# A change to a kernel

A Trainium2 kernel in raw Bass. Each change is traced through the code before it is run; then its result is given, and at the end why.

## The inputs

From the reference program:

~~~python
D_MODEL = 1024
BATCH = 1
SEQ = 256
DEPTH = 2
CHUNK = 64
N_META = 16
N_MIXERS = 2
EPS = 1e-6
GLA_HEADS = 4
GLA_KEY = D_MODEL // 2
GLA_DK = GLA_KEY // GLA_HEADS
GLA_DV = D_MODEL // GLA_HEADS
GLA_GATE_RANK = 16
GLA_TAU = 16.0
GLA_IN = 2 * GLA_KEY + 2 * D_MODEL
ATT_HEADS = 8
ATT_HEAD_DIM = D_MODEL // ATT_HEADS
KV_LATENT = 256
IDX_HEADS = 8
IDX_DIM = 64
TOPK_MAX = 256
Q_BLOCK = 128
DSA_IN = ATT_HEADS * ATT_HEAD_DIM + KV_LATENT + IDX_HEADS * IDX_DIM + IDX_DIM + IDX_HEADS
REL_BUCKETS = 32
REL_MAX_DIST = 128
D_FF = -(-(8 * D_MODEL) // (3 * 256)) * 256
N_GLA = (DEPTH + 1) // 2
N_DSA = DEPTH // 2
PAD = Q_BLOCK - N_META
N_A_LAYERS = DEPTH // 2
N_B_LAYERS = DEPTH - N_A_LAYERS
RMS_EPS = 1e-6
GN_EPS = 1e-5
ROPE_THETA = 10000.0
MASK_VALUE = -1e30
RET_HEADS = 4
RET_QK_DIM = D_MODEL // RET_HEADS
RET_V_DIM = 2 * D_MODEL // RET_HEADS
RET_IN = 2 * RET_HEADS * RET_QK_DIM + 2 * RET_HEADS * RET_V_DIM
MLA_HEADS = 8
MLA_NOPE = 128
MLA_ROPE = 64
def setup_inputs(seed=0):
    out = dict(first_inputs(seed))
    for name, value in second_inputs(seed + 1).items():
        if name != "x":
            out[name + "_2"] = value
    return out
def setup_inputs(seed=0):
    import zlib
    import numpy as np
    out = dict(_drawn_inputs(seed))
    spreads = {}
    factors = {'dsa_g_kv': 3.716,
     'norm_mix_g_2': 4.569,
     'norm_ffn_g_2': 4.986,
     'ret_gn_g_2': 8.0,
     'mla_norm_kv_g_2': 8.0,
     'mla_kv_a_norm_g_2': 8.0,
     'mla_q_a_norm_g_2': 8.0,
     'final_g_2': 2.783}
    for name, (base, spread) in spreads.items():
        noise = np.random.default_rng([zlib.crc32(name.encode()), seed]).standard_normal(out[name].shape)
        drawn = base * np.exp(spread * noise) if base else spread * noise
        out[name] = __import__('jax').numpy.asarray(drawn.astype(out[name].dtype))
    for name, factor in factors.items():
        out[name] = (out[name] * factor).astype(out[name].dtype)
    return out
~~~

## The kernel

This version passes the check below. Parts that the changes do not touch are left out, as marked.

~~~python
from contextlib import ExitStack
import numpy as np
import concourse.bass as bass
from concourse import mybir
F32 = mybir.dt.float32
F32R = mybir.dt.float32r
ALU = mybir.AluOpType
ACT = mybir.ActivationFunctionType
AX = mybir.AxisListType.X
P = 128
T = 272
NM = 16
TQ = 256
D = 1024
KC = 8
# ... lines 16 to 20 left out
NRAW = 3
# ... lines 22 to 37 left out
C_ID, C_COSR, C_SINR, C_COSM, C_SINM, C_SCAN, C_END = 0, 128, 400, 672, 944, 1216, 1488
ROWS = [("norm_mix", 16), ("norm_ffn", 16), ("norm_final", 8), ("gla_g_out", 8), ("gla_b_a", 4),
# ... lines 40 to 44 left out
    def wait_ge(self, sem, v):
        if v > self.top.get(sem.name, 0):
            self.top[sem.name] = v
            self.e.wait_ge(sem, v)
class Banks:
# ... lines 50 to 53 left out
    def take(self, w, key, by, steps=1):
        n = len(self.by)
        if n >= 4:
            w.wait_ge(self.sems[self.by[n - 4]], self.value[n - 4])
        self.count[by] += steps
        self.at[key] = n
        self.by.append(by)
        self.value.append(self.count[by])
        return self.banks[n % 4]
    def bank(self, key):
        return self.banks[self.at[key] % 4]
    def full(self, key):
        return self.s_full, self.filled[key]
    def emptied(self, key):
        n = self.at[key]
        return self.sems[self.by[n]], self.value[n]
    def empties(self, key, by):
        n = self.at[key]
        self.next[by] += 1
        assert self.by[n] == by and self.value[n] == self.next[by], key
        return self.sems[by]
class Split:
    def __init__(self, pair, s_hi, s_lo, base=0):
        self.pair, self.hi, self.lo = pair, pair[:, 0], pair[:, 1]
        self.s_hi, self.s_lo, self.base = s_hi, s_lo, base
def build(nc, A, out):
    ctx = ExitStack()
    with ctx:
        def sb(name, shape, dt=F32):
            return ctx.enter_context(nc.sbuf_tensor(name, shape, dt))
        def sem(name):
            return ctx.enter_context(nc.semaphore(name))
        h = sb("h", [P, KC, T])
        xx = sb("xx", [P, 2, KC, T], F32R)
        aa = sb("aa", [P, 2, FC, T], F32R)
        xh, xl, ah, al = xx[:, 0], xx[:, 1], aa[:, 0], aa[:, 1]
# ... lines 90 to 92 left out
        cst = sb("cst", [P, C_END])
        gains = sb("gains", [P, P])
        ones = sb("ones", [P, P])
# ... lines 96 to 106 left out
        psum = [ctx.enter_context(nc.psum_tensor(f"ps{i}", [P, 512], F32)) for i in range(8)]
        biasd = nc.dram_tensor("bias_rows", (8, NR * (LB + 1)), F32, kind="Internal").ap()
        ident = cst[:, C_ID:C_ID + P]
        gcol, off = {}, 0
        for name, n in ROWS:
            gcol[name] = off
            off += n
        def G(c):
            return gains[:, c:c + 1]
# ... lines 116 to 131 left out
        g_O = ar(KC, T)
        g_stage = arena[:, 0:3 * D].rearrange("p (a b) -> p a b", a=3)
        g_square = arena[:, ar.at:ar.at + D]
        g_diag = arena[:, ar.at + D:ar.at + D + 3 * P]
        g_S = [ar(5, 256) for _ in range(3)]
        grow = ar(P)
# ... lines 138 to 141 left out
        g_kept = [g_kf[:, c, :] for c in range(4)] + [ar(T) for _ in range(2)]
# ... lines 143 to 151 left out
        d_KT = ar(KC, T)
# ... lines 153 to 157 left out
        d_bias = ar(KC, NE)
        d_pt = [ar(5, P) for _ in range(2)]
        d_q = [ar(TQ) for _ in range(3)]
# ... lines 161 to 169 left out
        r_dk = [ar(DW) for _ in range(2)]
        r_sc = [ar(DW) for _ in range(2)]
# ... lines 172 to 176 left out
        m_q = [ar(TQ) for _ in range(3)]
        m_qr = ar(4, TQ)
        m_KT = ar(KC, T)
# ... lines 180 to 192 left out
        e_hg = ar(KC, TQ)
        e_res = ar(4, 512)
        e_fac = ar(2)
        rows = []
        for name, n in ROWS:
            src = A[name]
            src = src.rearrange("a (k n) -> (a k) n" if len(src.shape) == 2 else "(k n) -> k n", n=P)
            rows.append((gcol[name], n, src))
        slabs = []
        def wslab(W, r0, kc, c0, cols=256):
            src = W[r0 * P:(r0 + kc) * P, c0:c0 + cols].rearrange("(k p) n -> p k n", p=P)
# ... lines 204 to 207 left out
            slabs.append(([(view, src)], units))
# ... lines 209 to 213 left out
        def head_slab(W):
            def view(r):
                return r[:, 0:2048].rearrange("p (a d) -> p a d", a=16)
            src = W.rearrange("h (c p) d -> p (h c) d", p=P)
            slabs.append(([(view, src)],
                          [(lambda r, j=j: view(r)[:, 8 * j:8 * j + 8, :], 8) for j in range(2)]))
        def kvb_slab(W, c0):
            def view(r):
                return r[:, 0:2048].rearrange("p (k n) -> p k n", k=4)
            src = W[:, c0:c0 + 512].rearrange("(k p) n -> p k n", p=P)
            slabs.append(([(view, src)],
# ... lines 225 to 325 left out
        def pieces(u):
            s, view, kc = units[u]
            src = view(raw[s % NRAW])
            if kc == "pad":
                return [(src, slice(0, src.shape[2]))]
            if kc == "heads":
                return [(src[:, g], slice(32 * g, 32 * g + 32)) for g in range(4)]
            return [(src, slice(0, P))]
        PADS = [u for u in range(NU) if units[u][2] == "pad"]
        s_mm, s_ax = sem("s_mm"), sem("s_ax")
        s_dyl, s_myl, s_dout, s_mout = sem("s_dyl"), sem("s_myl"), sem("s_dout"), sem("s_mout")
        lin = Banks(psum[0:4], s_mm, {"D": sem("s_lin_dve"), "A": sem("s_lin_act"), "do": s_dout, "mo": s_mout})
        aux = Banks(psum[4:8], s_ax, {"D": sem("s_aux_dve"), "A": sem("s_aux_act"), "d": s_dyl, "m": s_myl})
        s_raw = [sem(f"s_raw{i}") for i in range(NRAW)]
        s_hi, s_lo, s_pad = sem("s_hi"), sem("s_lo"), sem("s_pad")
        s_const, s_id, s_tab, s_row0, s_row, s_meta, s_mz, s_tsq, s_tr, s_diag, s_a2 = (
            sem(n) for n in ("s_const", "s_id", "s_tab", "s_row0", "s_row", "s_meta", "s_mz", "s_tsq", "s_tr", "s_diag",
                             "s_a2"))
        s_x = [sem(f"s_x{i}") for i in range(2)]
        s_gx = sem("s_gx")
        s_xh, s_xl, s_sq, s_ssq = ([sem(f"{n}{i}") for i in range(9)] for n in ("s_xh", "s_xl", "s_sq", "s_ssq"))
# ... lines 347 to 367 left out
        def norm_x(i):
            return Split(xx, s_xh[i], s_xl[i])
# ... lines 370 to 382 left out
        def _(e):
# ... lines 384 to 407 left out
            def chunk(key, by, x, n0, n1, k0=0, part=None, pair=False):
                ps = lin.take(w, key, by)
                product(ps, x, n0, n1, k0, True, True, part, pair)
                lin.filled[key] = n_mm
            def together(keys, x, n0, n1, between=None, pair=False):
                banks = [lin.take(w, key, "D") for key in keys]
# ... lines 414 to 417 left out
                for key, ps in zip(keys, banks):
                    product(ps, x, n0, n1, 6, False, True, range(6, KC), pair)
                    lin.filled[key] = n_mm
            def wide(stage, x, n0, parts, side=0):
                if side:
                    together([(stage, "o", k) for k in range(side)], x, n0, T)
                for j in range(4):
                    k0 = 0
                    for p in range(parts):
                        n = unit_n(min(len(unit_end), NU - 1))
                        for c in range(2):
# ... lines 429 to 431 left out
                            ps = lin.take(w, key, "D") if p == 0 else lin.bank(key)
# ... lines 433 to 435 left out
            def rows(stage, x, ks):
                nonlocal n_mm
                u = len(unit_end)
                for j in range(KC):
                    if ks[0] == 0 and j % 2 == 0:
                        lin.take(w, (stage, "sum", j // 2), stage + "o", 2)
                    ps = lin.bank((stage, "sum", j // 2))[:, (j % 2) * TQ:(j % 2) * TQ + TQ]
                    for q, k in enumerate(ks):
# ... lines 444 to 450 left out
                        i = e.matmul(ps, lo[:, j, :], x.hi[:, k, NM:T], start=False,
                                     stop=(k == KC - 1 and j % 2 == 1))
                    if j == KC - 1 or (ks[-1] == KC - 1 and j % 2 == 1):
# ... lines 454 to 457 left out
            def small(key, by):
                return aux.take(w, key, by)
# ... lines 460 to 464 left out
            def total(key, by, s_sum, v, buf, n):
                ps = small(key, by)
                w.wait_ge(s_const, 4)
                w.wait_ge(s_sum, v)
                done(e.matmul(ps[:, 0:n], ones[:, :], buf[:, 0:n], start=True, stop=True), key)
            def to_tokens(key, src, s_src, v):
                ps = small(key, "A")
                w.wait_ge(s_src, v)
                for g in range(3):
                    i = e.transpose(ps[:, g * P:(g + 1) * P], src[:, WIN[g]:WIN[g] + P], ident)
                done(i, key)
            def ffn(f, n0, between):
                x = norm_x(2 * f + 1)
                together([(f, "g", 0), (f, "g", 1)], x, n0, T, lambda: total(
                    ("n", 2 * f + 1), "A", s_ssq[2 * f + 1], 13, ssq[0], T - n0), f in PAIRED)
                for j in range(FC // 2):
                    for c in range(4):
                        key = (f, "gu"[c // 2], 2 * j + c % 2)
                        if j or c >= 2:
# ... lines 484 to 489 stand in the diff
            done(e.transpose(ps[:, 0:16], grow[0:16, :], ident[0:16, 0:16]), "gain0")
            for b, (s_in, v) in enumerate(((s_x[0], 16), (s_meta, 16), (s_x[1], 16))):
                w.wait_ge(s_in, v)
                if b == 1:
                    w.wait_ge(s_mz, 1)
# ... lines 495 to 501 stand in the diff
                        i.then_inc(s_mm, 1)
                        n_mm += 1
                        lin.filled[key] = n_mm
                    elif b == 2:
                        done(i, key)
            x = norm_x(0)
            def gate(c):
                key = ("z", c)
                ps = small(key, "D")
                w.wait_ge(s_a2, 16)
                w.wait_ge(*lin.emptied("a1"))
# ... lines 513 to 541 left out
            done(e.matmul(ps[:, 0:T], ones[:, :], g_diag[:, P - NM:3 * P], start=True, stop=True), ("n", 0))
            ps = small("gain1", "D")
            w.wait_ge(s_row, 16 * (len(ROWS) - 1))
            done(e.transpose(ps[:, 0:P], grow[:, :], ident), "gain1")
# ... lines 546 to 638 left out
            for t in range(13):
                if t < 8:
                    chunk(("dq", t), "D", x, NM, T)
                else:
                    rows("d", y_dsa, [t - 8])
# ... lines 644 to 651 left out
            rows("d", y_dsa, [5, 6, 7])
            def new_meta(t):
                if t >= 8 and t % 2 == 0 and t < 24:
                    k = (t - 8) // 2
                    ps = small(("meta", k), "A")
                    w.wait_ge(s_rstage, 16)
                    done(e.transpose(ps[:, 0:NM], r_stage[0:NM, k * P:(k + 1) * P], ident[0:NM, 0:NM]), ("meta", k))
# ... lines 659 to 700 left out
            def both_totals():
                ps = small("both", "D")
                w.wait_ge(s_const, 4)
                w.wait_ge(s_both, 8)
                done(e.matmul(ps[:, 0:T], ones[:, :], ssq[1][:, :], start=True, stop=True), "both")
# ... lines 706 to 761 left out
            for t in range(13):
                if t < 8:
                    chunk(("mn", t), "A", x_cq, NM, T)
                else:
                    rows("m", y_mla, [t - 8])
# ... lines 767 to 772 left out
            rows("m", y_mla, [5, 6, 7])
# ... lines 774 to 791 left out
            for j in range(4):
                for p in range(3):
                    for c in range(2):
                        key = (3, "o", 2 * j + c)
                        ps = lin.take(w, key, "D") if p == 0 else lin.bank(key)
# ... lines 797 to 802 left out
            ps = lin.take(w, "fac", "A")
            w.wait_ge(s_ssq[8], 13)
            for b in range(2):
                i = e.matmul(ps[:, b:b + 1], ssq[0][:, b * P:(b + 1) * P], ones[:, 0:1], start=True, stop=True)
# ... lines 807 to 810 left out
        def _(e):
            w = Seen(e)
            u = 0
            def hi():
                nonlocal u
                if u == NU:
                    return
                s = units[u][0]
                w.wait_ge(s_raw[s % NRAW], raw_full[s])
                if u >= NFIRST:
                    w.wait_ge(s_mm, unit_end[u - NFIRST])
                if u in PADS:
                    w.wait_ge(s_pad, 2 * PADS.index(u) + 2)
                for a, cols in pieces(u):
                    i = e.activation(unit_hi(u)[:, :, cols], a, ACT.Copy)
                i.then_inc(s_hi, 1)
                u += 1
            def x_hi(i, k, n0, g, ready):
                w.wait_ge(*ready)
                e.activation(xh[:, k, n0:T], h[:, k, n0:T], ACT.Copy, scale=g).then_inc(s_xh[i], 1)
# ... lines 831 to 841 left out
            def rows_h(s_done, i, g):
                hi()
                table(ACT.Sqrt)
                for k in range(KC):
# ... lines 846 to 848 left out
            def root(key, width, eps, dst):
                ps = aux.bank(key)
                w.wait_ge(*aux.full(key))
                w.wait_ge(s_const, 4)
                e.activation(dst, ps[:, 0:dst.shape[1]], ACT.Sqrt, bias=eps[:, :], scale=1.0 / width).then_inc(
                    aux.empties(key, "A"), 1)
            def to_tokens(key, dst, s_zero, v):
# ... lines 856 to 858 left out
                e.activation(dst[0:NM, 0, :], ps[0:NM, 0:P], ACT.Copy)
                e.activation(dst[:, 1:3, :], ps[:, P:3 * P].rearrange("p (a b) -> p a b", a=2), ACT.Copy).then_inc(
                    aux.empties(key, "A"), 1)
            def ffn(f, n0, between):
# ... lines 863 to 871 left out
                def y_hi(c):
                    w.wait_ge(s_prod, FC * f + c + 1)
                    e.activation(ah[:, c, n0:T], tmp[2 * c % 6][:, 0:n], ACT.Copy).then_inc(s_fh, 1)
                for j in range(FC // 2):
                    for t in range(4):
                        hi()
                        if j == 0 and t == 2:
                            root(("n", 2 * f + 1), float(D), eps6, rbc[:, n0:T])
                            table(ACT.Silu)
                            silu(0)
                        if (j == 0 and t == 3) or (j > 0 and t == 2):
                            silu(2 * j + 1)
                        if j > 0 and t == 1:
                            silu(2 * j)
                        if t == 3:
                            y_hi(2 * j)
                        if j > 0 and t == 0:
# ... lines 889 to 903 stand in the diff
                w.wait_ge(*ring.full(("x", k)))
                e.activation(xh[:, k, :], ring.bank(("x", k))[:, P - NM:3 * P], ACT.Copy,
                             scale=G(gcol["norm_mix"] + k)).then_inc(s_xh[0], 1)
            def h_first(k):
                w.wait_ge(s_xl[0], k + 1)
# ... lines 909 to 930 stand in the diff
            def gla_k(c):
                to_tokens(("gk", c), g_kdt[:, :, c * P:(c + 1) * P], s_gv0, 1)
            def gla_read(c):
                for v in range(2):
                    key = ("gO", c, v)
                    w.wait_ge(*aux.full(key))
                    e.activation(g_O[:, 2 * c + v, :], aux.bank(key)[:, 0:T], ACT.Copy).then_inc(aux.empties(key, "A"), 1)
            def gla_y_hi(k):
                w.wait_ge(s_gmul, k + 1)
                e.activation(ah[:, k, :], g_O[:, k, :], ACT.Copy).then_inc(s_gyh, 1)
            hi()
# ... lines 942 to 945 left out
            for c in range(4):
                hi()
                if c == 0:
# ... lines 949 to 951 left out
                    e.activation(g_zb, g_zb, ACT.Exp, scale=-1.0).then_inc(s_gact, 1)
                    w.wait_ge(s_gact, 2)
                    e.activation(g_zb, g_zb, ACT.Ln, bias=one[:, :]).then_inc(s_gact, 1)
                if c == 3:
                    w.wait_ge(s_gdve, 10)
                    e.activation(g_za, g_za, ACT.Exp, scale=-1.0 / 16).then_inc(s_gact, 1)
                    e.activation(g_et[:, :, 0:1], g_zb[:, :, NM - 1:NM], ACT.Exp, scale=1.0 / 16).then_inc(s_gact, 1)
                    e.activation(g_et[:, :, 1:5], g_zb[:, :, 79:T:64], ACT.Exp, scale=1.0 / 16).then_inc(s_gact, 1)
# ... lines 960 to 993 left out
            wide("g", 1, 1, 0, lambda k: G(gcol["norm_ffn"] + k))
            def bias_rows(t):
# ... lines 996 to 999 left out
                if t in (9, 10):
# ... lines 1001 to 1003 left out
                    e.activation(d_brow[:, a * T:a * T + T], aux.bank(key)[0:8, 0:T], ACT.Copy).then_inc(
# ... lines 1005 to 1010 left out
            wide(0, 3, 2, 0, lambda k: G(gcol["norm_mix"] + 8 + k))
            def index_head(hd):
# ... lines 1013 to 1016 left out
                e.activation(d_relu[hd % 3], aux.bank(key)[:, 0:NE], ACT.Relu, scale=0.125).then_inc(
                    aux.empties(key, "A"), 1)
            def weights_turned(stage, hd, pt):
# ... lines 1020 to 1023 left out
                e.activation(pt[:, 0:2, :], aux.bank(key)[:, 0:2 * P].rearrange("p (a n) -> p a n", n=P), ACT.Copy).then_inc(
                    aux.empties(key, "A"), 1)
            def y_hi(stage, hd, signal):
                key = (stage + "V", hd)
                w.wait_ge(*aux.full(key))
                e.activation(ah[:, hd, NM:T], aux.bank(key)[:, 0:TQ], ACT.Copy).then_inc(signal, 1)
# ... lines 1030 to 1035 left out
            for c in range(4):
# ... lines 1037 to 1043 left out
                if c == 3:
                    for k in range(2):
                        w.wait_ge(s_dc, k + 1)
                        e.activation(ah[:, 8 + k, :], d_cf[:, k, :], ACT.Copy).then_inc(s_dch, 1)
            for hd in range(8):
# ... lines 1049 to 1056 left out
                e.activation(d_KT[:, hd, :], lin.bank(key)[:, 0:T], ACT.Copy).then_inc(lin.empties(key, "A"), 1)
# ... lines 1058 to 1061 left out
            for hd in range(8):
# ... lines 1063 to 1069 left out
                e.activation(tmp[hd % 6][:, :], lin.bank(key)[:, 0:T], ACT.Copy).then_inc(lin.empties(key, "A"), 1)
                if hd >= 1:
                    dsa_v(hd - 1)
            for t in range(14):
# ... lines 1074 to 1082 left out
                if 0 <= hd < 8:
                    for b in range(2):
                        Eb = d_E[hd % 5][:, KEYS[b]]
                        w.wait_ge(s_dmax, 3 * hd + 3)
                        e.activation(Eb, Eb, ACT.Exp, bias=d_stat[:, 1, 2 * hd + b:2 * hd + b + 1], scale=1.0,
                                     accum_out=d_stat[:, 2, 2 * hd + b:2 * hd + b + 1]).then_inc(s_dexp, 1)
            rows_h(s_dout, 3, lambda k: G(gcol["norm_ffn"] + 8 + k))
            def new_meta(t):
# ... lines 1091 to 1094 left out
                if t >= 9 and t % 2 == 1 and t < 25:
                    k = (t - 9) // 2
                    key = ("meta", k)
                    w.wait_ge(*aux.full(key))
                    e.activation(h[:, k, 0:NM], aux.bank(key)[:, 0:NM], ACT.Copy).then_inc(aux.empties(key, "A"), 1)
            ffn(1, NM, new_meta)
            w.wait_ge(*lin.full((1, "u", FC - 1)))
            for k in range(KC):
                w.wait_ge(*aux.emptied(("meta", k)))
                e.activation(xh[:, k, 0:NM], h[:, k, 0:NM], ACT.Copy, scale=G(gcol["norm_mix_g_2"] + k)).then_inc(s_metah, 1)
            w.wait_ge(s_gx, 2)
            wide(1, 3, 4, NM, lambda k: gx[:, k:k + 1])
            def ret_v(c):
# ... lines 1108 to 1111 left out
                e.activation(dst[0:RSIZE[2], 2, :], ps[0:RSIZE[2], 2 * P:3 * P], ACT.Copy)
                e.activation(dst[:, 0:2, :], ps[:, 0:2 * P].rearrange("p (a b) -> p a b", a=2), ACT.Copy).then_inc(
                    aux.empties(key, "A"), 1)
            def ret_out(c):
                key = ("rO", c)
                w.wait_ge(*aux.full(key))
                e.activation(r_kq[:, OC[c], :], aux.bank(key)[:, 0:T], ACT.Copy).then_inc(aux.empties(key, "A"), 1)
            def ret_after(s):
                hd, r = s // 8 - 1, s % 8
                if 0 <= hd < 4:
# ... lines 1122 to 1127 left out
                    if r == 7:
# ... lines 1129 to 1131 left out
                        e.activation(tmp[0][:, :], aux.bank(key)[:, 0:T], ACT.Copy, scale=1.0 / 512.0).then_inc(
# ... lines 1133 to 1136 left out
            def ret_y_hi(c):
                w.wait_ge(s_rmul, c + 1)
                e.activation(ah[:, c, :], r_kq[:, OC[c], :], ACT.Copy).then_inc(s_ryh, 1)
            for s in range(32):
# ... lines 1141 to 1145 left out
                if s == 1:
                    w.wait_ge(s_jr, 2)
                    w.wait_ge(*aux.emptied("both"))
                    e.activation(rbc[:, :], rbc[:, :], ACT.Sqrt, scale=1.0 / D).then_inc(s_rms, 1)
# ... lines 1150 to 1168 left out
            wide("r", 2, 5, 0, lambda k: G(gcol["norm_ffn_g_2"] + k))
            ffn(2, 0, lambda t: None)
            wide(2, 3, 6, NM, lambda k: G(gcol["norm_mix_g_2"] + 8 + k))
# ... lines 1172 to 1174 left out
            w.wait_ge(*lin.full((2, "o", KC - 1)))
            for k in range(KC):
                w.wait_ge(*lin.emptied((2, "o", k)))
                e.activation(ah[:, k, :], h[:, k, :], ACT.Copy, scale=G(gcol["mla_norm_kv_g_2"] + k)).then_inc(s_xkh, 1)
# ... lines 1179 to 1183 left out
            for c in range(2, 6):
# ... lines 1185 to 1187 left out
                if c == 5:
                    for k in range(4):
                        w.wait_ge(s_ckn, k + 1)
                        e.activation(ah[:, 8 + k, :], m_ck[:, k, :], ACT.Copy).then_inc(s_xch, 1)
            for hd in range(8):
# ... lines 1193 to 1196 left out
                if hd == 5:
                    for k in range(6):
                        w.wait_ge(s_cqn, k + 1)
                        e.activation(ah[:, 12 + k, NM:T], m_cq[:, k, :], ACT.Copy).then_inc(s_xqh, 1)
                key = ("mK", hd)
                w.wait_ge(*lin.full(key))
                e.activation(m_KT[:, hd, :], lin.bank(key)[:, 0:T], ACT.Copy).then_inc(lin.empties(key, "A"), 1)
# ... lines 1204 to 1210 left out
                e.activation(tmp[4 + hd % 2][:, :], lin.bank(key)[:, 0:T], ACT.Copy).then_inc(lin.empties(key, "A"), 1)
# ... lines 1212 to 1216 left out
            for t in range(13):
# ... lines 1218 to 1223 left out
                if 0 <= hd < 8:
# ... lines 1225 to 1228 left out
                    for b in range(2):
                        i = e.activation(m_E[hd % 4][:, KEYS[b]], aux.bank(key)[:, KEYS[b]], ACT.Exp,
                                         bias=m_stat[:, 1, 2 * hd + b:2 * hd + b + 1], scale=192.0 ** -0.5,
                                         accum_out=m_stat[:, 2, 2 * hd + b:2 * hd + b + 1])
                    i.then_inc(aux.empties(key, "A"), 1)
                if t < 8:
# ... lines 1235 to 1238 left out
                    e.activation(m_q[t % 3], lin.bank(key)[:, 0:TQ], ACT.Copy).then_inc(lin.empties(key, "A"), 1)
            rows_h(s_mout, 7, lambda k: G(gcol["norm_ffn_g_2"] + 8 + k))
            ffn(3, NM, lambda t: None)
            table(ACT.Sqrt)
            for j in range(4):
                for p in range(3):
                    for c in range(2):
                        hi()
                        if p == 2:
                            k = 2 * j + c
                            w.wait_ge(*lin.emptied((3, "o", k)))
                            e.activation(e_hg[:, k, :], h[:, k, NM:T], ACT.Copy, scale=G(gcol["final_g_2"] + k)).then_inc(
                                s_hg, 1)
            w.wait_ge(*lin.full("fac"))
            e.activation(e_fac, lin.bank("fac")[:, 0:2], ACT.Sqrt, bias=eps6[:, :], scale=1.0 / D).then_inc(
                lin.empties("fac", "A"), 1)
            for b in range(2):
# ... lines 1256 to 1258 left out
                e.activation(e_res[:, b, :], aux.bank(key)[:, :], ACT.Copy, scale=e_fac[:, b:b + 1]).then_inc(
                    aux.empties(key, "A"), 1)
        @block.vector
        def _(e):
# ... lines 1263 to 1265 left out
            def lo():
                nonlocal u
                if u == NU:
                    return
                w.wait_ge(s_hi, u + 1)
                if u >= NUNIT:
                    w.wait_ge(s_mm, unit_end[u - NUNIT])
                for a, cols in pieces(u):
                    i = e.tensor_tensor(unit_lo(u)[:, :, cols], a, unit_hi(u)[:, :, cols].bitcast(F32), ALU.subtract)
                i.then_inc(s_lo, 1)
                u += 1
            def x_lo(i, k, n0, g):
                w.wait_ge(s_xh[i], k + 1)
                e.scalar_tensor_tensor(xl[:, k, n0:T], h[:, k, n0:T], g, xh[:, k, n0:T].bitcast(F32), ALU.mult,
                                       ALU.subtract).then_inc(s_xl[i], 1)
            def scaled(key, dst, n0=0):
                w.wait_ge(*lin.full(key))
                e.tensor_tensor(dst, lin.bank(key)[:, 0:T - n0], rbc[:, n0:T], ALU.mult).then_inc(lin.empties(key, "D"), 1)
# ... lines 1284 to 1300 left out
                    e.tensor_tensor(h[:, k, NM:T], h[:, k, NM:T], t, ALU.add).then_inc(lin.empties(key, "D"), 1)
# ... lines 1302 to 1308 left out
            def rows_h(stage, s_done, i, g):
                lo()
                for j in range(KC // 2):
# ... lines 1312 to 1324 left out
            def wide(stage, parts, i, n0, x0, sq0, g, also=None):
                for j in range(4):
                    for p in range(parts):
                        for c in range(2):
                            lo()
                            k = 2 * j + c
                            if p == parts - 1 and k < KC - 1:
# ... lines 1332 to 1346 left out
            def ffn(f, n0, between):
# ... lines 1348 to 1369 left out
                def y_lo(c):
                    w.wait_ge(s_fh, FC * f + c + 1)
                    e.tensor_tensor(al[:, c, n0:T], tmp[2 * c % 6][:, 0:n], ah[:, c, n0:T].bitcast(F32),
                                    ALU.subtract).then_inc(s_fl, 1)
# ... lines 1374 to 1380 left out
                        if j > 0 and t == 0:
                            y_lo(2 * j - 1)
                        if j > 0 and t < 2:
                            gate(2 * j + t)
                        if t == 3:
                            y_lo(2 * j)
                        if t >= 2:
                            product(2 * j + t - 2)
                        between(4 * j + t)
                y_lo(FC - 1)
            e.memset(ones[:, :], 1.0).then_inc(s_const, 1)
# ... lines 1392 to 1419 stand in the diff
                e.tensor_scalar(g_za[:, c, :], aux.bank(key)[:, 0:T], G(gcol["gla_b_a"] + c), None, ALU.add).then_inc(
                    aux.empties(key, "D"), 1)
            def state(c):
                S = g_S[c % 3]
                for g in range(5):
                    key = ("gS", c, g)
                    w.wait_ge(*aux.full(key))
                    ps = aux.bank(key)
                    if g == 0:
                        if c == 3:
                            w.wait_ge(*aux.full(("gO", 0, 1)))
                        e.tensor_copy(S[:, 0, :], ps[:, 0:256]).then_inc(aux.empties(key, "D"), 1)
# ... lines 1432 to 1444 left out
            def gla_merge(k):
# ... lines 1446 to 1448 left out
                e.scalar_tensor_tensor(o, o, G(gcol["gla_g_out"] + k), g_kept[k % 6], ALU.mult, ALU.mult).then_inc(s_gmul, 1)
# ... lines 1450 to 1458 left out
            f0, m0 = gcol["norm_final"], gcol["norm_mix_g_2"]
            e.tensor_tensor(gx[:, 0:KC], gains[:, f0:f0 + KC], gains[:, m0:m0 + KC], ALU.mult).then_inc(s_gx, 1)
            e.tensor_tensor(gx[:, KC:2 * KC], gains[:, f0:f0 + KC], gains[:, f0:f0 + KC], ALU.mult).then_inc(s_gx, 1)
# ... lines 1462 to 1472 left out
            for c in range(4):
                lo()
                if c == 1:
                    w.wait_ge(s_gact, 3)
                    e.scalar_tensor_tensor(g_za, g_za, 0.0, g_zb, ALU.min, ALU.subtract).then_inc(s_gdve, 1)
                    w.wait_ge(s_gdve, 1)
                    w.wait_ge(s_tab, 16)
                    for q in range(4):
                        e.tensor_tensor_scan(g_zb[:, q, :], cst[:, C_SCAN:C_SCAN + T], g_za[:, q, :], 0.0, ALU.mult,
                                             ALU.add).then_inc(s_gdve, 1)
                if c == 2:
                    w.wait_ge(s_gdve, 5)
                    e.tensor_tensor(g_za[:, :, 0:NM], g_zb[:, :, 0:NM], g_zb[:, :, NM - 1:NM].broadcast_to([P, 4, NM]),
                                    ALU.subtract).then_inc(s_gdve, 1)
                    for q in range(4):
                        zc = g_zb[:, q, NM:T].rearrange("p (c n) -> p c n", n=64)
                        e.tensor_tensor(g_za[:, q, NM:T].rearrange("p (c n) -> p c n", n=64), zc,
                                        zc[:, :, 63:64].broadcast_to([P, 4, 64]), ALU.subtract).then_inc(s_gdve, 1)
# ... lines 1491 to 1517 left out
            for k in (6, 7):
                w.wait_ge(s_gyl, k)
                w.wait_ge(s_gyh, k + 1)
                e.tensor_tensor(al[:, k, :], g_O[:, k, :], ah[:, k, :].bitcast(F32), ALU.subtract).then_inc(s_gyl, 1)
            wide("g", 1, 1, 0, 0, 0, lambda k: G(gcol["norm_ffn"] + k))
            ffn(0, 0, lambda t: None)
            wide(0, 3, 2, 0, 0, 0, lambda k: G(gcol["norm_mix"] + 8 + k))
# ... lines 1525 to 1551 left out
            def y_lo(stage, hd, s_y):
# ... lines 1553 to 1555 left out
                e.tensor_tensor(al[:, hd, NM:T], aux.bank(key)[:, 0:TQ], ah[:, hd, NM:T].bitcast(F32),
                                ALU.subtract).then_inc(aux.empties(key, stage), 1)
# ... lines 1558 to 1569 left out
            for c in range(4):
# ... lines 1571 to 1578 left out
                if c == 2:
# ... lines 1580 to 1582 left out
                    for k in range(2):
                        e.scalar_tensor_tensor(d_cf[:, k, :], d_cf[:, k, :], G(gcol["dsa_g_kv"] + k), rst[0][:, :],
                                               ALU.mult, ALU.mult).then_inc(s_dc, 1)
                if c == 3:
                    for k in range(2):
                        w.wait_ge(s_dch, k + 1)
                        e.tensor_tensor(al[:, 8 + k, :], d_cf[:, k, :], ah[:, 8 + k, :].bitcast(F32),
                                        ALU.subtract).then_inc(s_dcl, 1)
# ... lines 1591 to 1631 left out
                    e.tensor_tensor(E, aux.bank(key)[:, 0:NE], d_bias[:, hd, :], ALU.add).then_inc(aux.empties(key, "D"), 1)
# ... lines 1633 to 1646 left out
            rows_h("d", s_dout, 3, lambda k: G(gcol["norm_ffn"] + 8 + k))
            def meta_square(t):
                if t >= 10 and t % 2 == 0 and t < 26:
                    k = (t - 10) // 2
                    m, total = h[:, k, 0:NM], ssq[1][:, 0:NM]
                    w.wait_ge(*aux.emptied(("meta", k)))
# ... lines 1653 to 1659 left out
            for k in range(KC):
                w.wait_ge(s_metah, k + 1)
                e.scalar_tensor_tensor(xl[:, k, 0:NM], h[:, k, 0:NM], G(gcol["norm_mix_g_2"] + k),
                                       xh[:, k, 0:NM].bitcast(F32), ALU.mult, ALU.subtract).then_inc(s_metal, 1)
            def both(k):
                total, g = ssq[1][:, NM:T], gx[:, KC + k:KC + k + 1]
# ... lines 1666 to 1682 left out
                e.tensor_tensor(tmp[last][:, 0:n], p1, s1, ALU.mult).then_inc(lin.empties(k1, "D"), 1)
                e.tensor_tensor(tmp[last + 1][:, 0:n], p2, c1, ALU.mult).then_inc(lin.empties(k2, "D"), 1)
# ... lines 1685 to 1689 left out
            def ret_after(s):
                hd, r = s // 8 - 1, s % 8
                if 0 <= hd < 4:
# ... lines 1693 to 1704 left out
                    if r == 7:
                        w.wait_ge(*aux.emptied(("rm", hd)))
                        for v in range(4):
                            o = r_kq[:, OC[4 * hd + v], :]
                            e.tensor_tensor(o, o, tmp[0][:, :], ALU.subtract).then_inc(s_rsub, 1)
# ... lines 1710 to 1718 left out
            def ret_merge(c):
# ... lines 1720 to 1722 left out
                e.scalar_tensor_tensor(o, o, G(gcol["ret_gn_g_2"] + c), r_kept[c % 2], ALU.mult, ALU.mult).then_inc(s_rmul, 1)
            r4, rq = rst[0][:, 0:TQ], rbc[:, NM:T]
            for s in range(32):
# ... lines 1726 to 1735 left out
                    e.tensor_tensor(rq, rq, ps[:, NM:T], ALU.add).then_inc(aux.empties("both", "D"), 1)
                if s == 2:
# ... lines 1738 to 1740 left out
                    e.tensor_tensor(r_cs, cst[:, C_COSR:C_COSR + T], rbc[:, :], ALU.mult).then_inc(s_rcs, 1)
                    e.tensor_tensor(r_sn, cst[:, C_SINR:C_SINR + T], rbc[:, :], ALU.mult).then_inc(s_rcs, 1)
# ... lines 1743 to 1748 left out
                if 12 <= s < 16:
                    for k in (2 * s - 24, 2 * s - 23):
                        e.scalar_tensor_tensor(h[:, k, NM:T], h[:, k, NM:T], G(gcol["norm_final"] + k), r4, ALU.mult,
# ... lines 1752 to 1773 left out
            wide("r", 2, 5, 0, 0, 0, lambda k: G(gcol["norm_ffn_g_2"] + k))
            ffn(2, 0, lambda t: None)
            wide(2, 3, 6, 0, NM, 0, lambda k: G(gcol["norm_mix_g_2"] + 8 + k))
            lo()
            for k in range(KC):
                w.wait_ge(s_xkh, k + 1)
                e.scalar_tensor_tensor(al[:, k, :], h[:, k, :], G(gcol["mla_norm_kv_g_2"] + k), ah[:, k, :].bitcast(F32),
                                       ALU.mult, ALU.subtract).then_inc(s_xkl, 1)
# ... lines 1782 to 1785 left out
            e.tensor_tensor(m_cs, cst[:, C_COSM:C_COSM + T], rbc[:, :], ALU.mult).then_inc(s_mcs, 1)
            e.tensor_tensor(m_sn, cst[:, C_SINM:C_SINM + T], rbc[:, :], ALU.mult).then_inc(s_mcs, 1)
# ... lines 1788 to 1801 left out
            for m in range(2):
                for n, op in ((0, ALU.subtract), (2, ALU.add)):
                    rows_ = slice(64 * m + 16 * n, 64 * m + 16 * n + 32)
                    e.tensor_tensor(m_km[rows_, m, :], tmp[n][low, :], tmp[n + 1][low, :], op).then_inc(s_km, 1)
            for c in range(2, 6):
                lo()
                if c == 4:
# ... lines 1809 to 1811 left out
                    for k in range(4):
                        e.scalar_tensor_tensor(m_ck[:, k, :], m_ck[:, k, :], G(gcol["mla_kv_a_norm_g_2"] + k),
                                               rst[0][:, :], ALU.mult, ALU.mult).then_inc(s_ckn, 1)
                if c == 5:
                    for k in range(4):
                        w.wait_ge(s_xch, k + 1)
                        e.tensor_tensor(al[:, 8 + k, :], m_ck[:, k, :], ah[:, 8 + k, :].bitcast(F32),
                                        ALU.subtract).then_inc(s_xcl, 1)
                scaled(("ma", c), m_cq[:, c, :], NM)
            for hd in range(8):
                lo()
                if hd == 4:
# ... lines 1824 to 1826 left out
                    for k in range(6):
                        e.scalar_tensor_tensor(m_cq[:, k, :], m_cq[:, k, :], G(gcol["mla_q_a_norm_g_2"] + k),
                                               rst[1][:, 0:TQ], ALU.mult, ALU.mult).then_inc(s_cqn, 1)
                if hd == 5:
                    for k in range(6):
                        w.wait_ge(s_xqh, k + 1)
                        e.tensor_tensor(al[:, 12 + k, NM:T], m_cq[:, k, :], ah[:, 12 + k, NM:T].bitcast(F32),
                                        ALU.subtract).then_inc(s_xql, 1)
                lo()
            for a in range(2):
# ... lines 1837 to 1841 left out
                rope(TQ, ("mr", a, 0), ("mr", a, 1), NM, T, cst[:, C_COSM + NM:C_COSM + T], cst[:, C_SINM + NM:C_SINM + T],
                     2 + 2 * a)
                w.wait_ge(*lin.emptied(("mr", a, 0)))
                for g in range(4):
                    rows_ = slice(32 * g, 32 * g + 32)
                    to = slice(64 * (g % 2), 64 * (g % 2) + 32)
                    i = e.tensor_tensor(m_qr[to, 2 * a + g // 2, :], tmp[0][rows_, 0:TQ], tmp[1][rows_, 0:TQ], ALU.subtract)
# ... lines 1849 to 1872 left out
            rows_h("m", s_mout, 7, lambda k: G(gcol["norm_ffn_g_2"] + 8 + k))
# ... lines 1874 to 1890 left out
        def _(e):
# ... lines 1892 to 1897 left out
            def squares(i, stage, n0, between=None):
                total = ssq[0][:, 0:T - n0]
                w.wait_ge(*aux.full(("n", i - 1)))
                for k in range(KC):
                    src, sq = h[:, k, n0:T], sqt[:, k % 2, 0:T - n0]
                    if k == 6 and between is not None:
                        pad(between)
                    if k < 6:
# ... lines 1906 to 1911 left out
                        e.tensor_tensor(sq if k else total, src, src, ALU.mult).then_inc(s_ssq[i], 1)
# ... lines 1913 to 1920 left out
            e.memset(g_stage[0:P - NM, 0, :], 0.0).then_inc(s_mz, 1)
# ... lines 1922 to 1924 left out
            def gla_y_lo(k):
                w.wait_ge(s_gyh, k + 1)
                e.tensor_tensor(al[:, k, :], g_O[:, k, :], ah[:, k, :].bitcast(F32), ALU.subtract).then_inc(s_gyl, 1)
            for c in range(4):
# ... lines 1929 to 1937 left out
                if c == 3:
                    for k in range(KC - 2):
# ... lines 1940 to 1970 left out
            def ret_rope(hd, a):
                c = 4 * a + hd
                w.wait_ge(*lin.emptied(("rkq", hd, 2 * a)))
                e.tensor_tensor(r_kq[:, 2 * c, :], tmp[0][:, :], tmp[1][:, :], ALU.subtract).then_inc(s_rrope, 1)
# ... lines 1975 to 1997 left out
            def ret_y_lo(c):
                w.wait_ge(s_ryh, c + 1)
                e.tensor_tensor(al[:, c, :], r_kq[:, OC[c], :], ah[:, c, :].bitcast(F32), ALU.subtract).then_inc(s_ryl, 1)
# ... lines 2001 to 2019 left out
            def low_rank_squares(total, src, key, first, s_sum, n):
                for k, c in enumerate(first):
                    sq = sqt[:, k % 2, 0:n]
                    w.wait_ge(*lin.emptied((key, c)))
                    e.tensor_tensor(sq if k else total, src[:, c, :], src[:, c, :], ALU.mult).then_inc(s_sum, 1)
# ... lines 2025 to 2041 left out
                w.wait_ge(s_mrc, hd + 1)
                for b in range(2):
                    Eb = E[:, KEYS[b]]
                    e.tensor_scalar(Eb, Eb, m_stat[:, 3, 2 * hd + b:2 * hd + b + 1], None, ALU.mult).then_inc(s_mp, 1)
            squares(7, "m", NM)
            squares(8, 3, NM)
        @block.sync
        def _(e):
            w = Seen(e)
            def bias_part(i):
                b, q = i % 2, i // 2 * NR
# ... lines 2053 to 2059 stand in the diff
                if s == NRAW:
                    for r0, n, src in rows[1:]:
                        e.dma_start(grow[r0:r0 + n, :], src).then_inc(s_row, 16)
                    e.dma_start(cst[:, P:C_END], A["c_tab"][:, P:C_END]).then_inc(s_tab, 16)
                if s >= NRAW:
                    w.wait_ge(s_hi, slab_end[s - NRAW] + 1)
                    w.wait_ge(s_lo, slab_end[s - NRAW] + 1)
                for view, src in loads:
                    e.dma_start(view(raw[s % NRAW]), src).then_inc(s_raw[s % NRAW], 16)
                if 31 <= s < 31 + 2 * (P // NR):
                    bias_part(s - 31)
# ... lines 2071 to 2076 left out
def tables():
# ... lines 2078 to 2090 left out
    scan = np.ones(T, f)
# ... lines 2092 to 2111 left out
_INS = ["x", "meta", "norm_mix", "norm_ffn", "norm_final", "gla_w_in", "gla_w_a1", "gla_w_a2", "gla_b_a", "gla_g_out",
# ... lines 2113 to 2116 left out
def kernel(**inputs):
# ... lines 2118 to 2120 left out
    arrays, A = {}, {}
    tab, hot, dec = tables()
    named = [(n, np.ascontiguousarray(inputs[n])) for n in _INS]
    for name, a in named + [("c_tab", tab), ("c_hot", hot), ("c_dec", dec)]:
        arrays["in_" + name] = a
        A[name] = nc.dram_tensor("in_" + name, a.shape, F32, kind="ExternalInput").ap()
# ... lines 2127 to 2130 left out
~~~

## The check

Each version is built for the chip and then run in the instruction-level simulator with its race detector on. The run must end, and the outputs must be finite and agree with the reference within bounds. A version can fail by a data race, a semaphore race, a deadlock, NaN or inf, wrong values, a read of memory that it has not written, or a refusal by the build. The simulator fills memory that was never written with NaN and refuses most reads of bytes that still belong to an earlier tile.

## Change 1, to the kernel above

~~~diff
--- before.py
+++ after.py
@@ -484,6 +484,9 @@
                             chunk(key, "D", x, n0, T, 0, None, f in PAIRED)
                         between(4 * j + c)
                 wide(f, ffn_y(f), n0, 3)
+            w.wait_ge(s_const, 1)
+            for _ in range(18):
+                e.matmul(psum[3][:, 0:P], ones[:, :], ones[:, :], start=True, stop=True)
             ps = small("gain0", "D")
             w.wait_ge(s_id, 16)
             w.wait_ge(s_row0, 16)
@@ -495,7 +498,7 @@
                 for k in range(KC):
                     ring = lin if k < 4 else aux
                     key = ("x", k)
-                    ps = ring.take(w, key, "A" if k < 2 else "D") if b == 0 else ring.bank(key)
+                    ps = ring.take(w, key, "A" if k == 1 else "D") if b == 0 else ring.bank(key)
                     n = (1, 0, 2)[b]
                     i = e.transpose(ps[:, n * P:(n + 1) * P], g_stage[:, n, k * P:(k + 1) * P], ident)
                     if b == 2 and k < 4:
@@ -889,15 +892,16 @@
                             y_hi(2 * j - 1)
                         between(4 * j + t)
                 y_hi(FC - 1)
+            e.dma_start(cst[:, 0:P], A["c_tab"][:, 0:P]).then_inc(s_id, 16)
+            e.dma_start(grow[0:16, :], rows[0][2]).then_inc(s_row0, 16)
+            e.dma_start(g_stage[P - NM:P, 0, :], A["meta"]).then_inc(s_meta, 16)
             w.wait_ge(s_const, 4)
             table(ACT.Sqrt)
-            e.dma_start(grow[0:16, :], rows[0][2]).then_inc(s_row0, 16)
-            e.dma_start(g_stage[P - NM:P, 0, :], A["meta"]).then_inc(s_meta, 16)
             w.wait_ge(s_gz, 1)
             e.dma_start(g_a2[0:16, :], A["gla_w_a2"][0]).then_inc(s_a2, 16)
             def token_squares(g, s_in):
                 w.wait_ge(s_in, 16)
-                w.wait_ge(s_tsq, g)
+                w.wait_ge(s_tsq, (1, 0, 2)[g])
                 e.activation(g_square, g_stage[:, g, :], ACT.Square, accum_out=token[:, g:g + 1]).then_inc(s_tsq, 1)
             def x_first(k):
                 ring = lin if k < 4 else aux
@@ -909,22 +913,20 @@
                 e.activation(h[:, k, :], lin.bank(("x", k))[:, P - NM:3 * P], ACT.Copy).then_inc(
                     lin.empties(("x", k), "A"), 1)
             w.wait_ge(s_mz, 1)
+            token_squares(1, s_x[0])
             token_squares(0, s_meta)
-            token_squares(1, s_x[0])
-            hi()
             w.wait_ge(*aux.emptied("gain0"))
             x_first(0)
-            x_first(1)
-            h_first(0)
-            for k in range(2, KC):
+            hi()
+            for k in range(1, KC):
                 x_first(k)
+            hi()
             h_first(1)
-            hi()
             token_squares(2, s_x[1])
             w.wait_ge(s_tsq, 3)
             e.activation(token, token, ACT.Sqrt, bias=eps6[:, :], scale=1.0 / D).then_inc(s_tr, 1)
+            hi()
             table(ACT.Exp)
-            hi()
             hi()
             def gla_v(c):
                 to_tokens(("gv", c), g_vt[:, :, c * P:(c + 1) * P], s_gv0, 1)
@@ -1392,28 +1394,32 @@
             e.memset(eps6[:, :], 1e-6).then_inc(s_const, 1)
             e.memset(eps5[:, :], 1e-5).then_inc(s_const, 1)
             e.memset(one[:, :], 1.0).then_inc(s_const, 1)
-            lo()
             w.wait_ge(*aux.full("gain0"))
             e.tensor_copy(gains[:, 0:16], aux.bank("gain0")[:, 0:16]).then_inc(aux.empties("gain0", "D"), 1)
+            def h_first(k):
+                ring = lin if k < 4 else aux
+                w.wait_ge(*ring.full(("x", k)))
+                e.tensor_copy(h[:, k, :], ring.bank(("x", k))[:, P - NM:3 * P]).then_inc(ring.empties(("x", k), "D"), 1)
+            h_first(0)
             for k in range(KC):
                 ring = lin if k < 4 else aux
                 w.wait_ge(s_xh[0], k + 1)
                 e.scalar_tensor_tensor(xl[:, k, :], ring.bank(("x", k))[:, P - NM:3 * P], G(gcol["norm_mix"] + k),
                                        xh[:, k, :].bitcast(F32), ALU.mult, ALU.subtract).then_inc(s_xl[0], 1)
-            def h_first(k):
-                ring = lin if k < 4 else aux
-                e.tensor_copy(h[:, k, :], ring.bank(("x", k))[:, P - NM:3 * P]).then_inc(ring.empties(("x", k), "D"), 1)
+                if k == 0:
+                    lo()
+            lo()
             h_first(2)
-            h_first(3)
-            lo()
             w.wait_ge(s_tr, 1)
             e.reciprocal(token, token).then_inc(s_tr, 1)
             w.wait_ge(s_tr, 2)
             for g in range(3):
                 e.tensor_scalar(g_diag[:, g * P:(g + 1) * P], ident, token[:, g:g + 1], None, ALU.mult).then_inc(s_diag, 1)
-            for k in range(4, KC):
+            for k in range(3, 6):
                 h_first(k)
             lo()
+            h_first(6)
+            h_first(7)
             def gate(c):
                 key = ("z", c)
                 w.wait_ge(*aux.full(key))
@@ -2053,7 +2059,6 @@
                 w.wait_ge(s_bd, 16)
                 e.dma_start(d_bias[q:q + NR, :, KEYS[b]], bass.AP(biasd.tensor, 255 - P * b - q, [
                     [LB, NR], [NR * (LB + 1), 8], [1, NKEY[b]]])).then_inc(s_bias, 16)
-            e.dma_start(cst[:, 0:P], A["c_tab"][:, 0:P]).then_inc(s_id, 16)
             for b in range(2):
                 e.dma_start(g_stage[:, 1 + b, :], A["x"][0, b * P:(b + 1) * P, :]).then_inc(s_x[b], 16)
             for s, (loads, made) in enumerate(slabs):
~~~

### Trace

1. The diff, in order.
- PE: a wait on `s_const` at 1, then 18 matmuls of `ones` by `ones` into `psum[3][:, 0:P]`.
- PE: the `by` of key `("x", 0)` goes from "A" to "D"; only k = 1 keeps "A".
- ACT: the `cst` identity load arrives from the sync queue, and the `grow` and meta loads move ahead of the `s_const` wait. `token_squares` waits on `(1, 0, 2)[g]`.
- ACT: squares run in the order 1, 0, 2. `h_first(0)` is gone, and the `hi()` calls are respaced.
- DVE: the first `lo()` moves after `xl` chunk 0. `h_first` gains a `full` wait, `h_first(0)` runs before the `xl` loop, and chunks 3 to 7 are regrouped around the last `lo()`.
- Sync: the identity load is removed.

2. Are the new matmuls legal and ordered? `e.memset(ones[:, :], 1.0).then_inc(s_const, 1)` is the first of four DVE increments, so value 1 means `ones` is written. The operands are [128,128] fp32 in SBUF, and the output is 512 bytes per partition of one bank. `psum[3]` is the lin bank of `("x", 3)`, whose transposes follow on the same engine; the Trainium skill's TensorE page says matmuls complete in program order. The three transposes cover columns 0:384, so no product of ones survives where `P - NM:3 * P` is read. No increment is attached, so `n_mm` stays correct. `total` still emits its wait for 4, since 4 exceeds the remembered 1.

3. Do the bank counts agree? Lin takes give x0 D=1, x1 A=1, x2 D=2, x3 D=3. Aux takes give gain0 D=1 and x4 to x7 D=2 to 5. The DVE empties in the order gain0, x0, x2, x3, x4, x5, x6, x7, and ACT empties x1. Every `assert` in `empties` holds. The wait for x7's reuse of gain0's bank is met by the gains copy.

4. Are the squares ordered? g = 1 waits 0 and raises `s_tsq` to 1; g = 0 waits 1; g = 2 waits 2; the root waits 3. `g_square` is therefore serialised. g = 0 has both `s_mz` and `s_meta` before it; g = 1 has `s_x[0]`.

5. Moved loads. `cst[:, 0:P]` still raises `s_id` by 16 and has one writer; PE waits 16 before any transpose. The DVE reads `ident` for `g_diag` after `s_xh`, which descends from those transposes. The meta load writes partitions 112 to 127 while the memset covers 0 to 111, so the two are disjoint. Neither moved load needs a DVE constant.

6. Can the respacing deadlock? ACT still makes four `hi()` calls here and the DVE three `lo()` calls. The first `lo()` needs `s_hi` 1, issued after `x_first(0)` and dependent on no `lo()`. ACT's `h_first(1)` needs `s_xl[0]` at 2, which follows that `lo()`. The second `lo()` needs `s_hi` 2, raised before `h_first(1)`. The DVE wait `s_tr` at 1 needs ACT's square 2 and root, neither of which waits on later DVE work. The third `lo()` needs the third `hi()`, before the Exp table. `NFIRST` and `NUNIT` are in left-out lines; nothing printed closes a cycle.

7. Who reads bank 0 now, and when? ACT `x_first(0)` executes `w.wait_ge(*ring.full(("x", k)))` and reads `ring.bank(("x", k))`, after `aux.emptied("gain0")`. The DVE `h_first(0)` follows the gain0 copy, waits the same `full`, and executes `e.tensor_copy(h[:, k, :], ring.bank(("x", k))[:, P - NM:3 * P])`. Both starts come from gain0's copy and the same `s_mm` value. Nothing puts one read after the other.

The old code had an order: ACT read x0 for `xh`, the DVE read it after `s_xh[0]` at 1, and ACT read it again only after `s_xl[0]` at 1. The remaining chunks keep such an order: x1's last read waits `s_xl[0]` at 2, and x2 to x7 are copied after all eight `xl`, each behind its `xh`. Only x0 lost it.

The Trainium skill's PSUM page counts two different engines on one bank and quadrant at once as a collision, ScalarE read with VectorE read included, and says the hardware does not arbitrate. Both reads cover all 128 partitions of `psum[0]`, hence all four quadrants. This is an unordered PSUM bank conflict.

8. Does the empty signal of x0 still mean that the bank is free? `h_first(0)` raises lin D to 1 with `lin.empties(("x", k), "D")`. After it, `e.scalar_tensor_tensor(xl[:, k, :], ring.bank(("x", k))...` with k = 0 still reads bank 0, after `s_xh[0]` reaches 1. The next lin take is n = 4, bank 0, waiting only for D at 1. Formerly its wait was A at 1, raised by an ACT copy that followed `s_xl[0]` at 1, so the signal covered every reader.

Could another wait protect the read? A product on chunk 0 needs `xh`, so ACT's read is over. If it also waits for `s_xl[0]` at 1 or `s_lo` at 1 before its first write, the `xl` read is over too, because `lo()` now follows it on the DVE. Those waits are in left-out lines of `product`. If the high-by-high matmul goes first on `s_hi` and `s_xh` alone, PE overwrites bank 0 under the DVE's read. The printed lines leave this second hazard open.

9. Other readers of x0. `h[:, 0, :]` is now written by the DVE; anyone who waits on `lin.emptied(("x", 0))` gets the D semaphore through the table. The copied data is the same, so values do not change by design. `gains` is written before `h_first(0)` and is not read by it.

10. Weighing. Counts, loads, squares and warm-up hold. The weak place is bank 0: `h_first(0)` runs beside `x_first(0)` with no edge between them, and it frees the bank before `xl` chunk 0 has read it. The first is a bank conflict visible in printed lines, possible on every run since both wake on the same transposes; the second depends on unseen waits. The forecast is a data race on the PSUM bank of `("x", 0)`. The doubt is whether the detector counts two reads as a conflict and whether `product` waits for the low half first.

Verdict before the run: it fails with a data race (chance of passing: 42 in 100).

### Result

The version failed with a data race.

~~~text
PsumBankConflict: PSUM bank conflict (core 0): Activation READ(ps0) and the earlier DVE READ(ps0) both use PSUM bank 0, partitions 0-31, and nothing orders them: the earlier instruction is DVE instruction #6 and engine Activation is only synchronized with DVE instructions through #5.
Prior Instruction I-14051 : DVE TensorCopy wait:S[s_mm]>=1 out=[dt.float32@h_set:[[2176, 128], [1, 272]]] in=[dt.float32@ps0_set+112:[[512, 128], [1, 272]]]  update:S[s_lin_dve]++1
Current Instruction I-11810 : ACT Activation wait:S[s_mm]>=1 out=[dt.float32r@xx_set:[[4352, 128], [1, 272]]] in=[dt.float32@ps0_set+112:[[512, 128], [1, 272]], 0, dt.float32@gains_set:[[128, 128], [1, 1]], 0] func=ActivationFunctionType.Copy  update:S[s_xh0]++1
~~~

## Trying a fix

Step 7 found it. DVE #6 is `h_first(0)`, after four memsets and gains copy #5, where ACT's wait stops. Both `ps0` reads wait only `s_mm`>=1. Placing the copy after `xl` chunk 0 supplies that order and also cures step 8's early release.

~~~diff
--- before.py
+++ after.py
@@ -1401,5 +1401,4 @@
                 w.wait_ge(*ring.full(("x", k)))
                 e.tensor_copy(h[:, k, :], ring.bank(("x", k))[:, P - NM:3 * P]).then_inc(ring.empties(("x", k), "D"), 1)
-            h_first(0)
             for k in range(KC):
                 ring = lin if k < 4 else aux
@@ -1408,4 +1407,5 @@
                                        xh[:, k, :].bitcast(F32), ALU.mult, ALU.subtract).then_inc(s_xl[0], 1)
                 if k == 0:
+                    h_first(0)
                     lo()
             lo()
~~~

The copy now follows the wait for `s_xh[0]` at 1, so ACT has finished with `ps0`, and lin D = 1 follows every read of that bank. The D order x0, x2, x3 is unchanged. ACT's `x_first(0)` needs only the gains copy, so no cycle appears. The remaining doubt is a later fault that the first one hid, likely among left-out readers of `h[:, 0, :]` or around the respaced `lo()` calls. Chance of passing: 85 in 100.

The patched version passed the check.

The run confirms that the reported conflict is gone and that nothing else fails; the patched version was not run on a chip. The patch cures the fault and adds no order beyond what bank 0 needs. It gives up the early start of `h_first(0)` beside `x_first(0)`. The forecast's "needs only the gains copy" holds for DVE work alone: `x_first(0)` also waits for `ring.full(("x", 0))`.

## Why change 1 failed

Two engines on one PSUM bank and quadrant need an order, reads included: the message and the Trainium skill's PSUM page both say so. The page measured ScalarE and VectorE reads together raising `PSUM_COLLISION`, mostly with wrong data, so on a chip the reads would collide whenever they overlapped. Before the change `s_xh[0]`, then `s_xl[0]`, passed the bank from ACT to DVE and back.

The trace in hindsight. Step 7 decided it: it named the two instructions and the missing edge. The result settles step 10's doubt whether the detector counts two reads as a conflict: it does.

Step 8's second hazard, `xl` chunk 0 reading bank 0 after `h_first(0)` has signalled it empty, rested on the left-out lines of `product`. The failing run stopped at the earlier conflict, so no run shows whether those lines would have covered it. The patched version does not have it: `h_first(0)` follows that `xl` read on the DVE, so the empty signal again comes from the bank's last reader.

Step 6 left `NFIRST` and `NUNIT` open. The failing run says nothing on them; the patched version ran to its end, so the respaced `hi()` and `lo()` calls close no cycle there.

To carry over. When a PSUM access moves from one engine to another, list every access to that bank, check that semaphores, directly or through a chain, order each pair from different engines that shares a quadrant, even if both only read, and check that what the bank's next writer waits for covers all the reads.
